# Two-layer trunk with token mixing, cross-attention and product-key expert layers

A Trainium2 kernel in raw Bass, and a series of changes to it. Each change is traced through the code, then its result is given.

Two layers each mix tokens, attend to a memory and add an expert layer, with the residual stream held in `xT`. An expert layer runs `TURNS` = 32 turns of `G` = 8 tokens: the pool gathers expert rows into `slot[j]`, the PE spreads a token through `x_turn` into `xb`, the DVE forms `dots`, the Activation engine makes `wts`, and the PE multiplies the second half of `slot[j]` into `po`. The DVE then adds `po` into eight columns of `xT`. Counting semaphores order the engines: `gathered`, `spread`, `dotted` and `weighed` link the steps of a token, while `expert_mm` (one count per token) and `added` (one per turn) release the buffers. The last of a token's eight matmuls carries the `expert_mm` increment, and the page "TensorE: Matmul & The Clock Gate" of the Trainium skill states that matmuls start and complete in program order, so one count covers all eight.

## The inputs

The reference program's inputs, by name, type and shape:

~~~text
x: float32 [1, 256, 1024]
mem: float32 [1, 256, 1024]
positions: int32 [1, 256]
ev_norm: float32 [1, 1024]
ev_w_in: float32 [1, 1024, 3088]
ev_gla_gate_up: float32 [1, 16, 256]
ev_gla_gate_b: float32 [1, 256]
ev_gla_out_norm: float32 [1, 128]
ev_w_out: float32 [1, 1024, 1024]
od_norm: float32 [1, 1024]
od_w_in: float32 [1, 1024, 2560]
od_q_norm: float32 [1, 64]
od_k_norm: float32 [1, 64]
od_conv_w: float32 [1, 4, 512]
od_conv_b: float32 [1, 512]
od_gate_a_w: float32 [1, 8, 64, 64]
od_gate_a_b: float32 [1, 512]
od_gate_x_w: float32 [1, 8, 64, 64]
od_gate_x_b: float32 [1, 512]
od_lambda: float32 [1, 512]
od_w_out: float32 [1, 1024, 1024]
xa_norm: float32 [2, 1024]
xa_mem_norm: float32 [2, 1024]
xa_wq: float32 [2, 1024, 512]
xa_wkv: float32 [2, 1024, 1024]
xa_q_norm: float32 [2, 128]
xa_k_norm: float32 [2, 128]
xa_wo: float32 [2, 512, 1024]
ffn_norm: float32 [2, 1024]
peer_wq: float32 [2, 1024, 2048]
peer_subkeys: float32 [2, 8, 2, 128, 128]
peer_u: float32 [2, 16384, 1024]
peer_v: float32 [2, 16384, 1024]
~~~

## The kernel

This version passes the check below. Parts that the changes do not touch are left out, as marked.

~~~python
import math
from contextlib import ExitStack
import concourse.bass as bass
import numpy as np
from concourse import mybir
D = 1024
T = 256
M = 256
P = 128
KC = D // P
TT = T // P
LAYERS = 2
BANKS = 8
BANK = 512
EPS = 1e-6
GLA_H, GLA_DK, GLA_DV, GLA_RANK, GLA_TAU = 4, 64, 128, 16, 16.0
GLA_CHUNK = 64
SB_H, SB_D = 8, 64
MO_H, MO_D = 8, 64
RG_W, RG_CONV, RG_C = 512, 4, 8.0
RG_B = 64
XA_H, XA_D = 4, 128
PE_H, PE_K, PE_KEYS, PE_DQ = 8, 16, 128, 128
EXPERTS = PE_KEYS * PE_KEYS
PAIRS = PE_H * PE_K
EV = dict(gq=0, gk=256, gv=512, gr=1024, gg=1536, sq=1552, sk=2064, sv=2576)
OD = dict(mq=0, mk=512, mv=1024, rx=1536, rg=2048)
RING = 4
BLOCK = 4096
VECS = {}
# ... lines 31 to 37 left out
NVEC = sum(n for _, n in VECS.values())
LEVELS = [P >> i for i in range(8)]
CONSTS = {}
# ... lines 41 to 44 left out
NCONST = sum(n for _, n in CONSTS.values())
G = 8
TURNS = T // G
def constants():
    c = np.zeros((P, NCONST), np.float32)
    def put(name, a):
        at, n = CONSTS[name]
        c[:, at:at + n] = np.asarray(a, np.float32).reshape(P, n)
# ... lines 53 to 71 left out
    def cols(w, at, n=512):
        return w[:, at:at + n].rearrange("(k p) n -> p k n", p=P)
    out = []
    def memory(l):
        out.append((f"xk{l}", cols(d[f"xa_wkv{l}"], 0), f"xk{l}.1"))
        out.append((f"xv{l}", cols(d[f"xa_wkv{l}"], 512), f"xv{l}.1"))
    def rest(l):
        out.append((f"xq{l}", cols(d[f"xa_wq{l}"], 0), f"xq{l}.1"))
        out.append((f"xo{l}", cols(d[f"xa_wo{l}"], 0, 1024), f"xo{l}.3"))
        for b in range(4):
            out.append((f"pq{l}{b}", cols(d[f"peer_wq{l}"], 512 * b), f"pq{l}.{2 * b + 1}"))
        out.append((f"sub{l}", d["subkeys"][l], f"ps{l}.7"))
# ... lines 84 to 106 left out
    def memory(l):
        jobs.extend([f"xk{l}.{i}" for i in range(2)] + [f"xkn{l}.{i}" for i in range(2)])
        jobs.extend(f"xv{l}.{i}" for i in range(2))
    def cross(l):
        jobs.append(f"norm_xa{l}")
        jobs.extend([f"xq{l}.{i}" for i in range(2)] + [f"xqn{l}.{i}" for i in range(2)])
        attention(f"xs{l}.", f"xt{l}.", f"xm{l}.", XA_H, 1)
        jobs.extend(f"xo{l}.{i}" for i in range(4))
    def peer(l):
        jobs.append(f"norm_ffn{l}")
        jobs.extend(f"pq{l}.{i}" for i in range(8))
        jobs.extend(f"ps{l}.{i}" for i in range(8))
        jobs.append(f"pt{l}")
# ... lines 120 to 142 left out
def trunk(nc, d, out_d):
    F, I32, U32 = mybir.dt.float32, mybir.dt.int32, mybir.dt.uint32
    ACT, ALU, AX = mybir.ActivationFunctionType, mybir.AluOpType, mybir.AxisListType
    X = AX.X
    JOB = psum_jobs()
    BLOCKS = weight_blocks(d)
    AT = {name: b for b, (name, _, _) in enumerate(BLOCKS)}
    with ExitStack() as ctx:
        def sb(name, shape, dt=F):
            return ctx.enter_context(nc.sbuf_tensor(name, shape, dt))
        def sem(name):
            return ctx.enter_context(nc.semaphore(name))
        xT = sb("xT", [P, KC, T])
        hT = sb("hT", [P, KC, T])
        memT = sb("memT", [P, KC, M])
        mixT = sb("mixT", [P, KC, T])
        sqb = sb("sqb", [P, KC * T])
        ring = sb("ring", [P, RING, BLOCK])
        arena = sb("arena", [P, 16384])
        vecs = sb("vecs", [P, NVEC])
        cst = sb("cst", [P, NCONST])
        w_gg = sb("w_gg", [P, KC, GLA_RANK])
        gate_up = sb("gate_up", [GLA_RANK, 2 * P])
        w_rg = sb("w_rg", [P, 2, 4, P])
        cosT = sb("cosT", [P, T])
        sinT = sb("sinT", [P, T])
        knT = sb("knT", [P, XA_H, M])
        vM = sb("vM", [P, 2, 512])
        red = sb("red", [P, T])
        rstd = sb("rstd", [P, T])
        small = sb("small", [P, 256])
        idxT = sb("idxT", [P, T], U32)
        gateT = sb("gateT", [P, T])
        idx_turn = sb("idx_turn", [P, G], U32)
        gate_turn = sb("gate_turn", [P, G])
        x_turn = sb("x_turn", [P, KC, G])
        dots = sb("dots", [P, G])
        gelus = sb("gelus", [P, G])
        wts = sb("wts", [P, G])
        ones_row = cst[:, CONSTS["ones"][0]:CONSTS["ones"][0] + 1].to_broadcast([P, T])
        def const(name):
            at, n = CONSTS[name]
            return cst[:, at:at + n]
        def vec(name):
            at, n = VECS[name]
            return vecs[:, at:at + n]
        ident, ones, head_ones = const("ident"), const("ones"), const("head_ones")
        def carve(at, *shape):
            n = 1
            for s in shape:
                n *= s
            assert at + n <= 16384
            v = arena[:, at:at + n]
            if len(shape) == 2:
                return v.rearrange("p (a b) -> p a b", b=shape[1])
            if len(shape) == 3:
                return v.rearrange("p (a b c) -> p a b c", b=shape[1], c=shape[2])
            if len(shape) == 4:
                return v.rearrange("p (a b c d) -> p a b c d", b=shape[1], c=shape[2], d=shape[3])
            return v
        gqk = carve(0, 4, T)
        gv = carve(1024, TT, 512)
        grT = carve(2048, 4, T)
        sqk = carve(3072, 8, T)
        sv = carve(5120, TT, 512)
        ggT = carve(6144, T)
        gy = carve(6400, 2, T)
# ... lines 210 to 241 left out
        s16 = carve(5120, TT, 16, PE_K)
        i16 = carve(5632, TT, 16, PE_K).bitcast(U32)
        i16f = carve(6144, TT, 16, PE_K)
        cand = carve(6656, PE_H, PE_K, PE_K)
        crep = carve(8704, PE_H, PE_K * PE_K)
        hot = carve(10752, PE_H, PE_K, PE_K)
        top = carve(12800, PE_H, PE_K)
        pos = carve(12928, PE_H, PE_K).bitcast(U32)
        pa = carve(13056, PE_H, PE_K).bitcast(U32)
        paf = carve(13184, 2, PE_H, PE_K)
        sel = carve(13440, 2, PE_H, PE_K)
# ... lines 253 to 256 left out
        psum = ctx.enter_context(nc.psum_tensor("psum", [P, BANKS, BANK], F))
# ... lines 258 to 298 left out
        mix_dve = sem("mix_dve")
        turn_idx = sem("turn_idx")
        slot_taken = sem("slot_taken")
        gathered = [sem(f"gathered{j}") for j in range(G)]
        turn_in = sem("turn_in")
# ... lines 304 to 306 left out
        weighed = sem("weighed")
        expert_mm = sem("expert_mm")
        added = sem("added")
        stored = sem("stored")
        block = ctx.enter_context(nc.Block())
        def full(eng, name):
            n = JOB[name]
            eng.wait_ge(psum_full[n % BANKS], n // BANKS + 1)
            return psum[:, n % BANKS, :]
        def bank_free(name):
            return psum_free[JOB[name] % BANKS]
        def copied(eng, *names):
            for name in names:
                n = JOB[name]
                eng.wait_ge(psum_free[n % BANKS], n // BANKS + 1)
        def parts(name, n):
            return [f"{name}{i}" for i in range(n)]
        def pairs(ap, n=T):
            return ap[:, 0:2 * n].rearrange("p (a t) -> p a t", t=n)
        NORM = {n: i + 1 for i, n in enumerate(["ev", "mem", "xa0", "ffn0", "od", "xa1", "ffn1"])}
        H = {n: i + 1 for i, n in enumerate(["ev", "xa0", "ffn0", "od", "xa1", "ffn1"])}
        HEAD = {"x0": 0, "m": XA_H, "x1": XA_H + MO_H}
        @block.sync
        def _(sp):
            sp.dma_start(xT[:], d["xT"]).then_inc(in_x, 16)
            sp.dma_start(cst[:], d["consts"]).then_inc(in_small, 16)
            sp.dma_start(vecs[:], d["vecs"]).then_inc(in_small, 16)
            sp.dma_start(w_gg[:], d["ev_w_in"][:, EV["gg"]:EV["gg"] + GLA_RANK]
                         .rearrange("(k p) n -> p k n", p=P)).then_inc(in_small, 16)
            sp.dma_start(gate_up[:], d["gate_up"]).then_inc(in_small, 16)
            def load(b):
                _, src, _ = BLOCKS[b]
                if b >= RING:
                    full(sp, BLOCKS[b - RING][2])
                dst = ring[:, b % RING, :]
                if len(src.shape) == 3:
                    dst = dst.rearrange("p (k n) -> p k n", n=src.shape[2])
                else:
                    dst = dst[:, 0:src.shape[1]]
                sp.dma_start(dst, src).then_inc(w_loaded[b % RING], 16)
            load(0)
            sp.dma_start(memT[:], d["memT"]).then_inc(in_mem, 16)
            for b in range(1, RING):
                load(b)
            sp.dma_start(w_rg[:], d["rg_gates"]).then_inc(in_mem, 16)
            sp.dma_start(sinT[:].bitcast(I32), d["positions"].to_broadcast([P, T])).then_inc(in_mem, 16)
            for b in range(RING, len(BLOCKS)):
                load(b)
            sp.wait_ge(added, LAYERS * TURNS)
            sp.dma_start(out_d, xT[:]).then_inc(stored, 16)
            sp.wait_ge(stored, 16)
        @block.tensor
        def _(pe):
            seen = [0]
            def job(name):
                n = JOB[name]
                assert n == seen[0], (name, n, seen[0])
                seen[0] += 1
                if n >= BANKS:
                    pe.wait_ge(psum_free[n % BANKS], n // BANKS)
                return psum[:, n % BANKS, :], psum_full[n % BANKS]
            def weights(name, shape3=None):
                b = AT[name]
                pe.wait_ge(w_loaded[b % RING], 16 * (b // RING + 1))
                n = shape3 or 512
                return ring[:, b % RING, :].rearrange("p (k n) -> p k n", n=n)
            def mm(out, lhsT, rhs, start=True, stop=True):
                return nc.tensor.matmul(out, lhsT, rhs, start=start, stop=stop)
            def features(name, w, col, rhs, nk=KC):
                o, done = job(name)
                for j in range(2):
                    for k in range(nk):
                        last = mm(o[:, j * T:(j + 1) * T], w[:, k, col + j * P:col + (j + 1) * P],
                                  rhs[:, k, :], k == 0, k == nk - 1)
                last.then_inc(done, 1)
                return last
            def rows(name, w, lhs, tile):
                o, done = job(name)
                for k in range(KC):
                    last = mm(o, lhs[:, k, tile * P:(tile + 1) * P], w[:, k, :], k == 0, k == KC - 1)
                last.then_inc(done, 1)
            def norm(name):
                pe.wait_ge(summed, NORM[name])
                o, done = job(f"norm_{name}")
                mm(o[:, 0:T], ones, red[:]).then_inc(done, 1)
# ... lines 392 to 450 left out
            def project_out(kind):
                for b in range(2):
                    w = weights(f"{kind}_out{b}")
                    for i in range(2):
                        features(f"{kind}_out{2 * b + i}", w, 2 * P * i, mixT)
            def peer(l):
                norm(f"ffn{l}")
                pe.wait_ge(h_ready, H[f"ffn{l}"])
                for b in range(4):
                    w = weights(f"pq{l}{b}")
                    for i in range(2):
                        features(f"pq{l}.{2 * b + i}", w, 2 * P * i, hT)
                b = AT[f"sub{l}"]
                pe.wait_ge(w_loaded[b % RING], 16 * (b // RING + 1))
                sub = ring[:, b % RING, 0:16 * PE_KEYS].rearrange("p (c n) -> p c n", n=PE_KEYS)
                copied(pe, *parts(f"pq{l}.", 8))
                for t in range(TT):
                    for g in range(4):
                        o, done = job(f"ps{l}.{4 * t + g}")
                        for c in range(4):
                            last = mm(o[:, c * P:(c + 1) * P], qpT[:, 4 * g + c, t * P:(t + 1) * P],
                                      sub[:, 4 * g + c, :])
                        last.then_inc(done, 1)
                pe.wait_ge(routed, l + 1)
                o, done = job(f"pt{l}")
                for t in range(TT):
                    nc.tensor.transpose(o[:, t * P:(t + 1) * P], eidx[:, t, :], ident)
                    last = nc.tensor.transpose(o[:, T + t * P:T + (t + 1) * P], gates[:, t, :], ident)
                last.then_inc(done, 1)
                copied(pe, f"pt{l}")
                at, turn_at = l * T, l * TURNS
                def spread_x(i, j):
                    if j >= 2:
                        pe.wait_ge(dotted, G * i + (at + j - 1))
                    for c in range(KC):
                        last = nc.tensor.transpose(xb[j % 2][:, c * P:(c + 1) * P],
                                                   x_turn[:, c, j:j + 1].to_broadcast([P, P]), ident)
                    last.then_inc(spread, 1)
                with pe.Fori(0, TURNS) as i:
                    pe.wait_ge(turn_in, 2 * i + (2 * turn_at + 2))
                    pe.wait_ge(added, i + turn_at)
                    spread_x(i, 0)
                    for j in range(G):
                        if j + 1 < G:
                            spread_x(i, j + 1)
                        pe.wait_ge(weighed, G * i + (at + j + 1))
                        for c in range(KC):
                            last = mm(po[:, c, j:j + 1], slot[j][:, D + c * P:D + (c + 1) * P], wts[:, j:j + 1])
                        last.then_inc(expert_mm, 1)
            pe.wait_ge(in_small, 64)
            norm("ev")
            norm("mem")
            pe.wait_ge(h_ready, H["ev"])
            w = weights("ev_qk")
            features("gq", w, 0, hT)
            features("gk", w, 256, hT)
            o, done = job("gg")
            for k in range(KC):
                last = mm(o[0:GLA_RANK, 0:T], w_gg[:, k, :], hT[:, k, :], k == 0, k == KC - 1)
            last.then_inc(done, 1)
            copied(pe, "gg")
            o, done = job("gate")
            for a in range(2):
                last = mm(o[:, a * T:(a + 1) * T], gate_up[:, a * P:(a + 1) * P], ggT[0:GLA_RANK, :])
            last.then_inc(done, 1)
            w = weights("ev_gv")
            rows("gv0", w, hT, 0)
            rows("gv1", w, hT, 1)
            for n in ("sq", "sk"):
                w = weights(f"ev_{n}")
                features(f"{n}0", w, 0, hT)
                features(f"{n}1", w, 256, hT)
            w = weights("ev_sv")
            rows("sv0", w, hT, 0)
            rows("sv1", w, hT, 1)
            w = weights("ev_gr")
            features("gr0", w, 0, hT)
            features("gr1", w, 256, hT)
            for li in range(len(LEVELS) + 1):
                if li == 0:
                    copied(pe, "gq", "gk")
                if li < len(LEVELS):
                    pe.wait_ge(level_in, li + 1)
# ... lines 534 to 637 left out
            def mo_flip(h):
                pe.wait_ge(probs_norm, HEAD["m"] + h + 1)
                o, done = job(f"mt{h}")
                for i in range(3):
                    last = nc.tensor.transpose(o[:, i * P:(i + 1) * P], mp[:, h % 2, i * P:(i + 1) * P], ident)
                last.then_inc(done, 1)
# ... lines 644 to 659 left out
        def _(act):
            count = [0]
            def link(ins):
                count[0] += 1
                ins.then_inc(act_chain, 1)
                act.wait_ge(act_chain, count[0])
            def fn(out, in_, f, **k):
                return nc.scalar.activation(out, in_, f, **k)
            def inv_root(out, sums, n):
                link(fn(out, sums, ACT.Ln, scale=1.0 / n, bias=EPS))
                return fn(out, out, ACT.Exp, scale=-0.5)
# ... lines 671 to 678 left out
            def square(name, src):
                if NORM[name] > 1:
                    act.wait_ge(summed, NORM[name] - 1)
                fn(sqb[:], src, ACT.Square).then_inc(squared, 1)
            def norm(name):
                o = full(act, f"norm_{name}")
                fn(rstd[:], o[:, 0:T], ACT.Ln, scale=1.0 / D, bias=EPS).then_inc(bank_free(f"norm_{name}"), 1)
                copied(act, f"norm_{name}")
                fn(rstd[:], rstd[:], ACT.Exp, scale=-0.5).then_inc(rstd_ready, 1)
            def project(names, dsts, scales=None):
                for i, (n, x) in enumerate(zip(names, dsts)):
                    copy_out(n, x, (scales or [1.0] * len(names))[i])
# ... lines 691 to 701 left out
            def memory(l):
                project([f"xk{l}.0", f"xk{l}.1"], [knT[:, 0:2, :], knT[:, 2:4, :]])
                head_norms(l, "xk", knT)
                project([f"xv{l}.0", f"xv{l}.1"], [vM[:, 0, :], vM[:, 1, :]])
            def cross(l):
                copied(act, *parts("ev_out" if l == 0 else "od_out", 4))
                square(f"xa{l}", xT[:].rearrange("p c t -> p (c t)"))
                norm(f"xa{l}")
                project([f"xq{l}.0", f"xq{l}.1"], [xqT[:, 0:2, :], xqT[:, 2:4, :]])
                head_norms(l, "xq", xqT)
                at = HEAD[f"x{l}"]
                def probs_of(h):
                    act.wait_ge(neg_max, at + h + 1)
                    o = full(act, f"xs{l}.{h}")
                    for q in range(TT):
                        ins = fn(xp[:, h % 2, q, :], o[:, q * M:(q + 1) * M], ACT.Exp, scale=XA_D ** -0.5,
                                 bias=small[:, 4 * (h % 2) + q:4 * (h % 2) + q + 1],
                                 accum_out=small[:, 4 * (h % 2) + 2 + q:4 * (h % 2) + 3 + q])
                        if q == 0:
                            link(ins)
                    ins.then_inc(bank_free(f"xs{l}.{h}"), 1)
                for h in range(XA_H + 2):
                    if h < XA_H:
                        probs_of(h)
                    if 0 <= h - 1 < XA_H:
                        copy_out(f"xt{l}.{h - 1}", xpt[:, (h - 1) % 2])
                    if h - 2 >= 0:
                        copy_out(f"xm{l}.{h - 2}", oT[:, h - 2, :])
            def peer(l):
                copied(act, *parts(f"xo{l}.", 4))
                square(f"ffn{l}", xT[:].rearrange("p c t -> p (c t)"))
                norm(f"ffn{l}")
                project([f"pq{l}.{i}" for i in range(8)], [qpT[:, 2 * i:2 * i + 2, :] for i in range(8)])
                for t in range(TT):
                    act.wait_ge(top_ready, TT * l + t + 1)
                    fn(top, top, ACT.Exp).then_inc(top_exp, 1)
                copied(act, f"pt{l}")
                at, turn_at = l * T, l * TURNS
                with act.Fori(0, TURNS) as i:
                    act.wait_ge(expert_mm, G * i + at)
                    nc.scalar.activation(gate_turn[:], gateT[:, bass.ds(i * G, G)], ACT.Copy).then_inc(turn_in, 1)
                    nc.scalar.activation(x_turn[:], hT[:, :, bass.ds(i * G, G)], ACT.Copy).then_inc(turn_in, 1)
                    act.wait_ge(turn_in, 2 * i + (2 * turn_at + 2))
                    for j in range(G):
                        act.wait_ge(dotted, G * i + (at + j + 1))
                        nc.scalar.activation(gelus[:, j:j + 1], dots[:, j:j + 1], ACT.Gelu).then_inc(gelu_done, 1)
                        act.wait_ge(gelu_done, G * i + (at + j + 1))
                        nc.scalar.activation(wts[:, j:j + 1], gelus[:, j:j + 1], ACT.Copy,
                                             scale=gate_turn[:, j:j + 1]).then_inc(weighed, 1)
            act.wait_ge(in_x, 16)
            square("ev", xT[:].rearrange("p c t -> p (c t)"))
            act.wait_ge(in_mem, 48)
            square("mem", memT[:].rearrange("p c t -> p (c t)"))
            norm("ev")
            act.wait_ge(h_ready, 1)
            norm("mem")
            project(["gq", "gk"], [gqk[:, 0:2, :], gqk[:, 2:4, :]], [GLA_DK ** -0.5, 1.0])
            copy_out("gg", ggT[0:GLA_RANK, :])
            copied(act, "gate")
            link(fn(gl, gy, ACT.Abs))
            link(fn(gl, gl, ACT.Exp, scale=-1.0))
            fn(gl, gl, ACT.Ln, bias=1.0).then_inc(gate_log, 1)
            project(["gv0", "gv1"], [gv[:, 0, :], gv[:, 1, :]])
            project(["sq0", "sq1"], [sqk[:, 0:2, :], sqk[:, 2:4, :]], [SB_D ** -0.5] * 2)
            for li, m in enumerate(LEVELS):
                act.wait_ge(dist_ready, li + 1)
                e = dec[:, li].rearrange("p a (n m) -> p (a n) m", m=2 * m)
                fn(e[:, :, m:], e[:, :, m:], ACT.Exp, scale=1.0 / GLA_TAU).then_inc(decay_ready, 1)
                fn(e[:, :, :m], e[:, :, :m], ACT.Exp, scale=-1.0 / GLA_TAU).then_inc(decay_ready, 1)
            project(["sk0", "sk1"], [sqk[:, 4:6, :], sqk[:, 6:8, :]])
            project(["sv0", "sv1"], [sv[:, 0, :], sv[:, 1, :]])
            project(["gr0", "gr1"], [grT[:, 0:2, :], grT[:, 2:4, :]])
            act.wait_ge(tables, 1)
# ... lines 775 to 783 left out
                o = full(act, f"glan{i}")
                r = sqb[:, 1024 + i * 512:1024 + (i + 1) * 512]
                fn(r, o, ACT.Ln, scale=1.0 / GLA_DV, bias=EPS).then_inc(bank_free(f"glan{i}"), 1)
                copied(act, f"glan{i}")
                fn(r, r, ACT.Exp, scale=-0.5).then_inc(gla_gate, 1)
            def sb_soften(h):
                o = full(act, f"sbz{h}")[:, 0:3 * P]
                if h >= 3:
                    act.wait_ge(sb_rem, h - 2)
                a = sb_abs[:, h % 3, :]
                link(fn(a, o, ACT.Abs))
                link(fn(a, a, ACT.Exp, scale=-1.0))
                fn(a, a, ACT.Ln, bias=1.0).then_inc(sb_soft, 1)
            def sb_weigh(h):
                o = full(act, f"sbr{h}")[:, 0:3 * P]
                if h >= 3 and (h - 3) % 2 == 0:
                    act.wait_ge(sb_mixed, (h - 3) // 2 + 1)
                fn(sb_w[:, h % 3, :], o, ACT.Exp).then_inc(bank_free(f"sbr{h}"), 1)
            for h in range(SB_H + 2):
                if h < SB_H:
                    sb_soften(h)
                if 0 <= h - 1 < SB_H:
                    sb_weigh(h - 1)
                if h - 2 >= 0 and (h - 2) % 2:
                    copy_out(f"sbo{(h - 2) // 2}", mixT[:, 4 + (h - 2) // 2, :])
            act.wait_ge(gla_out, 1)
            memory(0)
            cross(0)
            peer(0)
            l1 = small[:, 16:20]
            link(fn(l1, vec("lam"), ACT.Abs))
            link(fn(l1, l1, ACT.Exp, scale=-1.0))
            fn(l1, l1, ACT.Ln, bias=1.0).then_inc(lam_a, 1)
            act.wait_ge(added, TURNS)
            square("od", xT[:].rearrange("p c t -> p (c t)"))
            norm("od")
            act.wait_ge(summed, NORM["od"])
            for i in range(4):
                copy_out(f"mqk{i}", mqk[:, 2 * i:2 * i + 2, :])
                copied(act, f"mqk{i}")
                fn(sqb[:, i * 512:(i + 1) * 512], mqk[:, 2 * i:2 * i + 2, :].rearrange("p a t -> p (a t)"),
                   ACT.Square).then_inc(mo_sq, 1)
            for i in range(4):
                o = full(act, f"mqkn{i}")
                r = sqb[:, i * 512:(i + 1) * 512]
                fn(r, o, ACT.Ln, scale=1.0 / MO_D, bias=EPS).then_inc(bank_free(f"mqkn{i}"), 1)
                copied(act, f"mqkn{i}")
                fn(r, r, ACT.Exp, scale=-0.5).then_inc(mo_rstd, 1)
            project(["mv0", "mv1", "rx0", "rx1", "rg0", "rg1"],
                    [mv[:, 0, :], mv[:, 1, :], rxT[:, 0:2, :], rxT[:, 2:4, :], rgT[:, 0:2, :], rgT[:, 2:4, :]])
            act.wait_ge(lam_b, 1)
            for c in range(4):
                o = full(act, f"rgate{c}")
                for j in range(2):
                    ins = fn(gax[:, c, j, :], o[:, j * T:(j + 1) * T], ACT.Exp, scale=-1.0,
                             bias=small[:, 24 + 4 * j + c:25 + 4 * j + c])
                    if j == 0:
                        link(ins)
                ins.then_inc(bank_free(f"rgate{c}"), 1)
            def mo_probs(h):
                act.wait_ge(neg_max, HEAD["m"] + h + 1)
                s = ms_sb[:, h % 2, :]
                b = 4 * (h % 2)
                link(fn(mp[:, h % 2, 0:P], s[:, 0:P], ACT.Exp, scale=MO_D ** -0.5, bias=small[:, b:b + 1],
                        accum_out=small[:, b + 2:b + 3]))
                fn(mp[:, h % 2, P:3 * P], s[:, P:3 * P], ACT.Exp, scale=MO_D ** -0.5,
                   bias=small[:, b + 1:b + 2], accum_out=small[:, b + 3:b + 4]).then_inc(probs, 1)
            def mo_flipped(h):
                if h >= 2 and h % 2 == 0:
                    act.wait_ge(mo_mixed, h // 2)
                copy_out(f"mt{h}", mpt[:, h % 2, :])
# ... lines 855 to 871 left out
        def _(dve):
            V = nc.vector
            count = [0]
            def step(ins):
                count[0] += 1
                ins.then_inc(dve_chain, 1)
            def settle():
                dve.wait_ge(dve_chain, count[0])
            def link(ins):
                step(ins)
                settle()
            def norm(name, src, gain, dst, ready):
                dve.wait_ge(squared, NORM[name])
                V.tensor_reduce(red[:], sqb[:].rearrange("p (c t) -> p t c", t=T), X, ALU.add).then_inc(summed, 1)
                dve.wait_ge(rstd_ready, NORM[name])
                if name == "mem":
                    link(V.tensor_tensor(dst, src, rstd[:].rearrange("p (a t) -> p a t", a=1).to_broadcast([P, KC, T]), ALU.mult))
                    return
                for c in range(KC):
                    ins = V.scalar_tensor_tensor(dst[:, c, :], src[:, c, :], gain[:, c:c + 1], rstd[:], ALU.mult, ALU.mult)
                    if c < KC - 1:
                        step(ins)
                ins.then_inc(ready, 1)
            def residual(names):
                for i, name in enumerate(names):
                    o = full(dve, name)
                    x2 = xT[:, 2 * i:2 * i + 2, :]
                    V.tensor_tensor(x2, x2, pairs(o), ALU.add).then_inc(bank_free(name), 1)
# ... lines 900 to 918 left out
                def maxima(h):
                    o = full(dve, f"xs{l}.{h}")
                    b = 4 * (h % 2)
                    link(V.tensor_reduce(small[:, 8 + b:10 + b], pairs(o, M), X, ALU.max))
                    V.tensor_scalar(small[:, b:b + 2], small[:, 8 + b:10 + b], -(XA_D ** -0.5), None, ALU.mult)\
                        .then_inc(neg_max, 1)
# ... lines 925 to 940 left out
            def peer(l):
                norm(f"ffn{l}", xT, vec(f"ffn_norm{l}"), hT, h_ready)
                NEG = -3.0e38
# ... lines 944 to 996 left out
                    i2 = i16f[:, t].rearrange("p (h c) k -> p h c k", c=2)
                    for c in range(2):
                        for h in range(PE_H):
                            step(V.tensor_tensor(hot[:, h], paf[:, c, h].rearrange("p (k o) -> p k o", o=1).to_broadcast([P, PE_K, PE_K]),
                                                 iota, ALU.is_equal))
                        settle()
                        for h in range(PE_H):
                            step(V.tensor_tensor(hot[:, h], hot[:, h], i2[:, h, c, :].rearrange("p (o k) -> p o k", o=1)
                                                 .to_broadcast([P, PE_K, PE_K]), ALU.mult))
                        settle()
                        link(V.tensor_reduce(sel[:, c], hot, X, ALU.add))
                    e_ = eidx[:, t].rearrange("p (h k) -> p h k", k=PE_K)
                    link(V.scalar_tensor_tensor(e_, sel[:, 0], float(PE_KEYS), sel[:, 1], ALU.mult, ALU.add))
                    link(V.tensor_scalar(e_, e_, float(l * EXPERTS), None, ALU.add))
                    dve.wait_ge(top_exp, TT * l + t + 1)
                    link(V.tensor_reduce(small[:, 48:56], top, X, ALU.add))
                    link(V.reciprocal(small[:, 56:64], small[:, 48:56]))
                    ins = V.tensor_tensor(gates[:, t].rearrange("p (h k) -> p h k", k=PE_K), top,
                                          small[:, 56:64].rearrange("p (h o) -> p h o", o=1).to_broadcast([P, PE_H, PE_K]), ALU.mult)
                    if t < TT - 1:
                        link(ins)
                ins.then_inc(routed, 1)
                o = full(dve, f"pt{l}")
                step(V.tensor_copy(idxT[:], o[:, 0:T]))
                V.tensor_copy(gateT[:], o[:, T:2 * T]).then_inc(bank_free(f"pt{l}"), 1)
                at, turn_at = l * T, l * TURNS
                with dve.Fori(0, TURNS) as i:
                    for j in range(G):
                        dve.wait_ge(gathered[j], 16 * i + 16 * (turn_at + 1))
                        dve.wait_ge(spread, G * i + (at + j + 1))
                        V.tensor_tensor_reduce(out=junk, in0=slot[j][:, 0:D], in1=xb[j % 2], scale=1.0, scalar=0.0,
                                               op0=ALU.mult, op1=ALU.add, accum_out=dots[:, j:j + 1]).then_inc(dotted, 1)
                        dve.wait_ge(dotted, G * i + (at + j + 1))
                    dve.wait_ge(expert_mm, G * i + (at + G))
                    xs = xT[:, :, bass.ds(i * G, G)]
                    V.tensor_tensor(xs, xs, po, ALU.add).then_inc(added, 1)
                dve.wait_ge(added, (l + 1) * TURNS)
            dve.wait_ge(in_small, 64)
            dve.wait_ge(in_x, 16)
            step(V.memset(qs, 0.0))
            step(V.memset(ks, 0.0))
            step(V.memset(attn, 0.0))
            norm("ev", xT, vec("ev_norm"), hT, h_ready)
            dve.wait_ge(in_mem, 48)
            norm("mem", memT[:], None, memT[:], None)
            ang, kk = cosT[:], red[:]
            tmp = rstd[:]
            link(V.tensor_copy(ang, sinT[:].bitcast(I32)))
            link(V.tensor_scalar(ang, ang, const("inv_freq"), None, ALU.mult))
            link(V.tensor_scalar(kk, ang, 1.0 / (2 * math.pi), 12582912.0, ALU.mult, ALU.add))
            link(V.tensor_scalar(kk, kk, 12582912.0, None, ALU.subtract))
            c1 = 6.28125
            c2 = float(np.float32(np.floor((2 * math.pi - c1) * 2 ** 21) / 2 ** 21))
            c3 = 2 * math.pi - c1 - c2
            for c_ in (c1, c2, c3):
                link(V.scalar_tensor_tensor(ang, kk, -c_, ang, ALU.mult, ALU.add))
            link(V.tensor_scalar(sinT[:], ang, 3.1415925, -3.1415925, ALU.min, ALU.max))
            link(V.tensor_scalar(ang, ang, math.pi / 2, None, ALU.add))
            link(V.tensor_scalar(tmp, ang, math.pi, None, ALU.is_gt))
            link(V.scalar_tensor_tensor(ang, tmp, -2 * math.pi, ang, ALU.mult, ALU.add))
            V.tensor_scalar(ang, ang, 3.1415925, -3.1415925, ALU.min, ALU.max).then_inc(tables, 1)
            o = full(dve, "gate")
            step(V.tensor_scalar(gy[:, 0, :], o[:, 0:T], vec("gate_b")[:, 0:1], None, ALU.add))
            V.tensor_scalar(gy[:, 1, :], o[:, T:2 * T], vec("gate_b")[:, 1:2], None, ALU.add)\
                .then_inc(bank_free("gate"), 1)
            dve.wait_ge(gate_log, 1)
            link(V.scalar_tensor_tensor(gl, gy, 0.0, gl, ALU.min, ALU.subtract))
            for a in range(2):
                step(V.tensor_tensor_scan(gy[:, a, :], ones_row, gl[:, a, :], 0.0, ALU.mult, ALU.add))
            settle()
# ... lines 1067 to 1105 left out
            level_scores(len(LEVELS))
            dve.sem_inc(scores_in, 1)
            def sb_remain(h):
                o = full(dve, f"sbz{h}")[:, 0:3 * P]
# ... lines 1110 to 1117 left out
            def sb_mask(h):
                copied(dve, f"sbr{h}")
                w_ = sb_w[:, h % 3, :]
                V.scalar_tensor_tensor(w_, w_, 1.0, const("past"), ALU.min, ALU.mult).then_inc(sb_wt, 1)
# ... lines 1122 to 1179 left out
            for c in range(4):
                link(V.tensor_scalar(la[:, c, :], gax[:, c, 0, :], small[:, 20 + c:21 + c], None, ALU.mult))
            dve.sem_inc(decay_log, 1)
            dve.wait_ge(conv_ready, 4)
            link(V.tensor_tensor(xcT, xcT, gax[:, :, 1, :], ALU.mult))
# ... lines 1185 to 1192 left out
                    .then_inc(neg_max, 1)
            def mo_div(h):
                dve.wait_ge(probs, h + 1)
                b = 4 * (h % 2)
                link(V.reciprocal(small[:, b + 2:b + 4], small[:, b + 2:b + 4]))
                step(V.tensor_scalar(mp[:, h % 2, 0:P], mp[:, h % 2, 0:P], small[:, b + 2:b + 3], None, ALU.mult))
                V.tensor_scalar(mp[:, h % 2, P:3 * P], mp[:, h % 2, P:3 * P], small[:, b + 3:b + 4], None, ALU.mult)\
                    .then_inc(probs_norm, 1)
            for h in range(MO_H + 1):
                if h < MO_H:
                    mo_max(h)
                if h >= 1:
                    mo_div(h - 1)
            dve.wait_ge(decay_act, 1)
            link(V.tensor_scalar(rden, th, -1.0, 1.0, ALU.mult, ALU.add))
            link(V.reciprocal(rden, rden))
            link(V.scalar_tensor_tensor(th, th, -2.0, rden, ALU.mult, ALU.mult))
            dve.sem_inc(root_in, 1)
            dve.wait_ge(root_out, 1)
            link(V.tensor_tensor(xcT, xcT, th, ALU.mult))
            for c in range(4):
                step(V.tensor_tensor_scan(rden[:, c, :], ra[:, c, :], xcT[:, c, :], 0.0, ALU.mult, ALU.add))
            settle()
            dve.wait_ge(rg_gelu, 1)
            V.tensor_tensor(mixT[:, 4:8, :], rden, rgT, ALU.mult).then_inc(mix_dve, 1)
            copied(dve, *parts("mm", 4))
            memory(1)
            head_norm(1, "xk", knT)
            residual([f"od_out{i}" for i in range(4)])
            cross(1)
            peer(1)
        @block.gpsimd
        def _(pool):
            def take(j):
                nc.gpsimd.indirect_dma_start(slot[j], None, d["experts"],
                                             bass.IndirectOffsetOnAxis(ap=idx_turn[:, j:j + 1], axis=0))\
                    .then_inc(gathered[j], 16)
            for l in range(LAYERS):
                at, turn_at = l * T, l * TURNS
                copied(pool, f"pt{l}")
                nc.gpsimd.tensor_copy(idx_turn[:], idxT[:, 0:G]).then_inc(turn_idx, 1)
                pool.wait_ge(turn_idx, turn_at + 1)
                for j in range(G):
                    take(j)
                with pool.Fori(1, TURNS) as i:
                    for j in range(G):
                        pool.wait_ge(gathered[j], 16 * i + 16 * turn_at)
                    nc.gpsimd.tensor_copy(idx_turn[:], idxT[:, bass.ds(i * G, G)]).then_inc(turn_idx, 1)
                    pool.wait_ge(turn_idx, i + (turn_at + 1))
                    for j in range(G):
                        pool.wait_ge(expert_mm, G * i + (at + j + 1 - G))
                        pool.sem_inc(slot_taken, 1)
                        take(j)
def kernel(**inputs):
    from concourse import bacc
    from concourse.bass_utils import run_bass_kernel_spmd
    a = {k: np.asarray(v) for k, v in inputs.items()}
    def columns(v, n=P):
        return np.ascontiguousarray(v.reshape(-1, n).T)
    def transposed(x):
        return np.ascontiguousarray(x.T.reshape(-1, P, x.shape[0]).transpose(1, 0, 2))
    vecs = np.zeros((P, NVEC), np.float32)
    def put(name, v):
        at, n = VECS[name]
        vecs[:, at:at + n] = v
    put("ev_norm", columns(a["ev_norm"][0]))
    put("od_norm", columns(a["od_norm"][0]))
    for l in range(LAYERS):
        put(f"xa_norm{l}", columns(a["xa_norm"][l]))
        put(f"xa_mem_norm{l}", columns(a["xa_mem_norm"][l]))
        put(f"ffn_norm{l}", columns(a["ffn_norm"][l]))
        put(f"xa_q_norm{l}", columns(a["xa_q_norm"][l]))
        put(f"xa_k_norm{l}", columns(a["xa_k_norm"][l]))
    put("gate_b", columns(a["ev_gla_gate_b"][0]))
    put("gla_out_norm", columns(a["ev_gla_out_norm"][0]))
    put("mo_q_norm", columns(np.concatenate([a["od_q_norm"][0]] * 2)))
    put("mo_k_norm", columns(np.concatenate([a["od_k_norm"][0]] * 2)))
    cw = a["od_conv_w"][0].reshape(RG_CONV, 4, P)
    put("conv_w", cw.transpose(2, 1, 0).reshape(P, 4 * RG_CONV))
    put("conv_b", columns(a["od_conv_b"][0]))
    put("gate_a_b", columns(a["od_gate_a_b"][0]))
    put("gate_x_b", columns(a["od_gate_x_b"][0]))
    put("lam", columns(a["od_lambda"][0]))
    rg = np.zeros((P, 2, 4, P), np.float32)
    for i, name in enumerate(("od_gate_a_w", "od_gate_x_w")):
        for b in range(8):
            r = slice(64 * (b % 2), 64 * (b % 2) + 64)
            rg[r, i, b // 2, r] = a[name][0, b]
    sub = a["peer_subkeys"].reshape(LAYERS, 16, PE_KEYS, PE_DQ).transpose(0, 3, 1, 2)
    arrays = {
        "xT": transposed(a["x"][0]), "memT": transposed(a["mem"][0]),
        "positions": np.ascontiguousarray(a["positions"]),
        "consts": constants(), "vecs": vecs, "rg_gates": rg,
        "gate_up": np.ascontiguousarray(a["ev_gla_gate_up"][0]),
        "ev_w_in": np.ascontiguousarray(a["ev_w_in"][0]), "ev_w_out": np.ascontiguousarray(a["ev_w_out"][0]),
        "od_w_in": np.ascontiguousarray(a["od_w_in"][0]), "od_w_out": np.ascontiguousarray(a["od_w_out"][0]),
        "subkeys": np.ascontiguousarray(sub).reshape(LAYERS, PE_DQ, 16 * PE_KEYS),
        "experts": np.concatenate([a["peer_u"].reshape(-1, D), a["peer_v"].reshape(-1, D)], 1),
    }
    for l in range(LAYERS):
        for name in ("xa_wq", "xa_wkv", "xa_wo", "peer_wq"):
            arrays[f"{name}{l}"] = np.ascontiguousarray(a[name][l])
    nc = bacc.Bacc("TRN2", target_bir_lowering=False, num_devices=1)
    d = {n: nc.dram_tensor(f"in_{n}", x.shape, mybir.dt.from_np(x.dtype), kind="ExternalInput").ap()
         for n, x in arrays.items()}
    out_d = nc.dram_tensor("out_0", (P, KC, T), mybir.dt.float32, kind="ExternalOutput").ap()
    trunk(nc, d, out_d)
    r = run_bass_kernel_spmd(nc, [{f"in_{n}": x for n, x in arrays.items()}], core_ids=[0])
    y = r.results[0]["out_0"]
    return np.ascontiguousarray(y.transpose(1, 0, 2).reshape(D, T).T).reshape(1, T, D)
~~~

## The check

Each version is built for the chip and then run in the instruction-level simulator with its race detector on. The run must end, and the outputs must be finite and agree with the reference within bounds. A version can fail by a data race (a PSUM bank conflict among them), a semaphore race, a deadlock, NaN or inf, wrong values, a read of memory that it has not written, or a refusal by the build. The simulator fills memory that was never written with NaN and refuses most reads of bytes that still belong to an earlier tile.

## Change 1, to the kernel above

~~~diff
--- before.py
+++ after.py
@@ -352,7 +352,7 @@
             sp.dma_start(sinT[:].bitcast(I32), d["positions"].to_broadcast([P, T])).then_inc(in_mem, 16)
             for b in range(RING, len(BLOCKS)):
                 load(b)
-            sp.wait_ge(added, LAYERS * TURNS)
+            sp.wait_ge(added, LAYERS * TURNS + 1)
             sp.dma_start(out_d, xT[:]).then_inc(stored, 16)
             sp.wait_ge(stored, 16)
         @block.tensor
@@ -488,7 +488,7 @@
                     last.then_inc(spread, 1)
                 with pe.Fori(0, TURNS) as i:
                     pe.wait_ge(turn_in, 2 * i + (2 * turn_at + 2))
-                    pe.wait_ge(added, i + turn_at)
+                    pe.wait_ge(added, i + (turn_at + 1))
                     spread_x(i, 0)
                     for j in range(G):
                         if j + 1 < G:
@@ -497,6 +497,7 @@
                         for c in range(KC):
                             last = mm(po[:, c, j:j + 1], slot[j][:, D + c * P:D + (c + 1) * P], wts[:, j:j + 1])
                         last.then_inc(expert_mm, 1)
+            pe.sem_inc(expert_mm, 1)
             pe.wait_ge(in_small, 64)
             norm("ev")
             norm("mem")
@@ -738,7 +739,7 @@
                 copied(act, f"pt{l}")
                 at, turn_at = l * T, l * TURNS
                 with act.Fori(0, TURNS) as i:
-                    act.wait_ge(expert_mm, G * i + at)
+                    act.wait_ge(expert_mm, G * i + (at + 1))
                     nc.scalar.activation(gate_turn[:], gateT[:, bass.ds(i * G, G)], ACT.Copy).then_inc(turn_in, 1)
                     nc.scalar.activation(x_turn[:], hT[:, :, bass.ds(i * G, G)], ACT.Copy).then_inc(turn_in, 1)
                     act.wait_ge(turn_in, 2 * i + (2 * turn_at + 2))
@@ -814,7 +815,7 @@
             link(fn(l1, vec("lam"), ACT.Abs))
             link(fn(l1, l1, ACT.Exp, scale=-1.0))
             fn(l1, l1, ACT.Ln, bias=1.0).then_inc(lam_a, 1)
-            act.wait_ge(added, TURNS)
+            act.wait_ge(added, TURNS + 1)
             square("od", xT[:].rearrange("p c t -> p (c t)"))
             norm("od")
             act.wait_ge(summed, NORM["od"])
@@ -1027,10 +1028,11 @@
                         V.tensor_tensor_reduce(out=junk, in0=slot[j][:, 0:D], in1=xb[j % 2], scale=1.0, scalar=0.0,
                                                op0=ALU.mult, op1=ALU.add, accum_out=dots[:, j:j + 1]).then_inc(dotted, 1)
                         dve.wait_ge(dotted, G * i + (at + j + 1))
-                    dve.wait_ge(expert_mm, G * i + (at + G))
+                    dve.wait_ge(expert_mm, G * i + (at + G + 1))
                     xs = xT[:, :, bass.ds(i * G, G)]
                     V.tensor_tensor(xs, xs, po, ALU.add).then_inc(added, 1)
-                dve.wait_ge(added, (l + 1) * TURNS)
+                dve.wait_ge(added, (l + 1) * TURNS + 1)
+            dve.sem_inc(added, 1)
             dve.wait_ge(in_small, 64)
             dve.wait_ge(in_x, 16)
             step(V.memset(qs, 0.0))
@@ -1240,7 +1242,7 @@
                     nc.gpsimd.tensor_copy(idx_turn[:], idxT[:, bass.ds(i * G, G)]).then_inc(turn_idx, 1)
                     pool.wait_ge(turn_idx, i + (turn_at + 1))
                     for j in range(G):
-                        pool.wait_ge(expert_mm, G * i + (at + j + 1 - G))
+                        pool.wait_ge(expert_mm, G * i + (at + j + 2 - G))
                         pool.sem_inc(slot_taken, 1)
                         take(j)
 def kernel(**inputs):
~~~

The change adds one increment of `expert_mm` at the head of the PE program and one of `added` at the head of the DVE program, and raises the waits on both by one. Two things are to be checked: whether every wait on `expert_mm` and `added` still names the same turn's event, and whether both added increments are reached without depending on a wait that needs them.

With the new increment, the PE's group for slot `j` of turn `i` brings `expert_mm` to `G * i + at + j + 2`. The Activation engine's `G * i + (at + 1)` names the end of turn `i - 1`, the DVE's `G * i + (at + G + 1)` the turn's eighth group, and the pool's `G * i + (at + j + 2 - G)` group `j` of turn `i - 1`.

The add of turn `i` brings `added` to `i + turn_at + 2`. The PE's `i + (turn_at + 1)` names the add before the turn; the DVE asks for 33 and 65, the Activation engine for 33, the sync engine for 65. Layer 0 leaves 257 and 33, the first thresholds of layer 1. Every wait names its old event.

`pe.sem_inc(expert_mm, 1)` and `dve.sem_inc(added, 1)` stand in front of each engine's `wait_ge(in_small, 64)`, at the head of its program, so neither depends on any wait. In the first turn the Activation engine needs `expert_mm` at 1 and the PE needs `added` at 1, and both are there.

Verdict: it passes the check.

Result: the version passed the check.

## Change 2, on top of change 1

~~~diff
--- before.py
+++ after.py
@@ -173,7 +173,7 @@
         small = sb("small", [P, 256])
         idxT = sb("idxT", [P, T], U32)
         gateT = sb("gateT", [P, T])
-        idx_turn = sb("idx_turn", [P, G], U32)
+        idx_turn = sb("idx_turn", [P, 2, G], U32)
         gate_turn = sb("gate_turn", [P, G])
         x_turn = sb("x_turn", [P, KC, G])
         dots = sb("dots", [P, G])
@@ -1225,26 +1225,34 @@
             peer(1)
         @block.gpsimd
         def _(pool):
-            def take(j):
+            def take(j, odd):
                 nc.gpsimd.indirect_dma_start(slot[j], None, d["experts"],
-                                             bass.IndirectOffsetOnAxis(ap=idx_turn[:, j:j + 1], axis=0))\
+                                             bass.IndirectOffsetOnAxis(ap=idx_turn[:, odd, j:j + 1], axis=0))\
                     .then_inc(gathered[j], 16)
             for l in range(LAYERS):
                 at, turn_at = l * T, l * TURNS
                 copied(pool, f"pt{l}")
-                nc.gpsimd.tensor_copy(idx_turn[:], idxT[:, 0:G]).then_inc(turn_idx, 1)
-                pool.wait_ge(turn_idx, turn_at + 1)
+                nc.gpsimd.tensor_copy(idx_turn[:, 0, :], idxT[:, 0:G]).then_inc(turn_idx, 1)
+                nc.gpsimd.tensor_copy(idx_turn[:, 1, :], idxT[:, G:2 * G]).then_inc(turn_idx, 1)
+                pool.wait_ge(turn_idx, turn_at + 2)
                 for j in range(G):
-                    take(j)
-                with pool.Fori(1, TURNS) as i:
-                    for j in range(G):
-                        pool.wait_ge(gathered[j], 16 * i + 16 * turn_at)
-                    nc.gpsimd.tensor_copy(idx_turn[:], idxT[:, bass.ds(i * G, G)]).then_inc(turn_idx, 1)
-                    pool.wait_ge(turn_idx, i + (turn_at + 1))
+                    take(j, 0)
+                def turn(i, odd):
                     for j in range(G):
                         pool.wait_ge(expert_mm, G * i + (at + j + 2 - G))
                         pool.sem_inc(slot_taken, 1)
-                        take(j)
+                        take(j, odd)
+                def next_indices(i, odd):
+                    for j in range(G):
+                        pool.wait_ge(gathered[j], 16 * i + 16 * turn_at)
+                    nc.gpsimd.tensor_copy(idx_turn[:, odd, :], idxT[:, bass.ds(i * G + G, G)]).then_inc(turn_idx, 1)
+                    pool.wait_ge(turn_idx, i + (turn_at + 2))
+                with pool.Fori(0, TURNS // 2 - 1) as n:
+                    turn(2 * n + 1, 1)
+                    next_indices(2 * n + 1, 0)
+                    turn(2 * n + 2, 0)
+                    next_indices(2 * n + 2, 1)
+                turn(TURNS - 1, 1)
 def kernel(**inputs):
     from concourse import bacc
     from concourse.bass_utils import run_bass_kernel_spmd
~~~

The change gives `idx_turn` two halves, copies each turn's indices one turn ahead, and unrolls the pool loop by two around `turn` and `next_indices`. Two things are to be checked: whether each half of `idx_turn` is rewritten only after the gathers reading it have landed, and whether the `turn_idx` and `expert_mm` thresholds match the counts reached in every turn of both layers.

`turn(2 * n + 1, 1)` gathers through half 1; `next_indices(2 * n + 1, 0)` then writes half 0, last used by turn `2 * n`. Its wait on each `gathered[j]` is `16 * i + 16 * turn_at` with `i` = `2 * n + 1`, so turns 0 to `2 * n` have landed: `take(j)` of turn `2 * n + 1` was issued after group `j` of turn `2 * n`, which needed that turn's gather, so the newer gather cannot fill the count in its place. With `i` = `2 * n + 2` the same wait protects half 1. Layer 1's first two copies follow `copied(pool, f"pt{l}")`, and the DVE frees that bank after its layer 0 loop, which waited for all 32 gathers of every slot.

`turn_idx` gains 2 at the head and 30 in 15 trips, so 32 per layer, equal to `TURNS`. After the copy in `next_indices` it stands at `i + (turn_at + 2)`, the awaited value. That copy reads turn `i + 1`'s columns, which end at 256 for `i` = 30.

`turn` runs for 1 to 31 with `G * i + (at + j + 2 - G)`. Given the head increment, that is group `j` of turn `i - 1`, the slot's last reader.

Verdict: it passes the check.

Result: the version passed the check.

## Change 3, on top of change 1

~~~diff
--- before.py
+++ after.py
@@ -739,7 +739,7 @@
                 copied(act, f"pt{l}")
                 at, turn_at = l * T, l * TURNS
                 with act.Fori(0, TURNS) as i:
-                    act.wait_ge(expert_mm, G * i + (at + 1))
+                    act.wait_ge(expert_mm, G * i + at)
                     nc.scalar.activation(gate_turn[:], gateT[:, bass.ds(i * G, G)], ACT.Copy).then_inc(turn_in, 1)
                     nc.scalar.activation(x_turn[:], hT[:, :, bass.ds(i * G, G)], ACT.Copy).then_inc(turn_in, 1)
                     act.wait_ge(turn_in, 2 * i + (2 * turn_at + 2))
~~~

The change lowers the wait on `expert_mm` at the head of the Activation engine's turn loop by one, while the PE program's initial increment stays. Two things are to be checked: whether the last read of `gate_turn` in the previous turn is ordered before its rewrite, and whether the PE's transposes of `x_turn` are complete before `x_turn` is rewritten.

The last read of `gate_turn` in turn 0 is the `ACT.Copy` with `scale=gate_turn[:, j:j + 1]` at `j` = 7, which raises `weighed` to 8. The Activation engine's turn loop has no wait on `weighed`; the PE waits on it, before group 7. In turn 1 the lowered wait is `G * i + at` = 8, and the head increment plus groups 0 to 6 already make 8. Group 6 waited for `weighed` at 7, so the reads of columns 0 to 6 are ordered and the read of column 7 is not. The rewrite of `gate_turn` can therefore start while the read of column 7 is unfinished: the Trainium skill's page "ScalarE: Activation LUTs" says back-to-back ACTIVATEs overlap, and issue order alone is no completion. The write races with that read.

`x_turn` is read by `spread_x`, whose last transpose for `j` = 7 raises `spread` to 8. The DVE waits for that before the dot product that raises `dotted` to 8, and the Activation engine waited for `dotted` at 8 inside turn 0. The transposes are complete, so `x_turn` is safe; `gate_turn` alone is exposed.

Verdict: it fails with a data race.

Result: the version failed with a data race.

~~~text
RaceCondition: Single-core race (core 0)
WRITE(gate_turn) without proper synchronization with prior op READ(gate_turn) which is Activation instruction #153, but this WRITE is only synchronized with Activation instructions through #152.
Prior Instruction I-2510 : ACT Activation wait:S[gelu_done]>=R[Activation_tmp_2505] out=[dt.float32@wts_set+7:[[8, 128], [1, 1]]] in=[dt.float32@gelus_set+7:[[8, 128], [1, 1]], 0, dt.float32@gate_turn_set+7:[[8, 128], [1, 1]], 0] func=ActivationFunctionType.Copy  update:S[weighed]++1
Current Instruction I-2454 : ACT Activation out=[dt.float32@gate_turn_set:[[8, 128], [1, 8]]] in=[dt.float32@gateT_set:R[Activation_tmp_2452][[256, 128], [1, 8]], 0, 1, 0] func=ActivationFunctionType.Copy  update:S[turn_in]++1
~~~

## Change 4, on top of change 1

~~~diff
--- before.py
+++ after.py
@@ -352,7 +352,7 @@
             sp.dma_start(sinT[:].bitcast(I32), d["positions"].to_broadcast([P, T])).then_inc(in_mem, 16)
             for b in range(RING, len(BLOCKS)):
                 load(b)
-            sp.wait_ge(added, LAYERS * TURNS + 1)
+            sp.wait_ge(added, LAYERS * TURNS)
             sp.dma_start(out_d, xT[:]).then_inc(stored, 16)
             sp.wait_ge(stored, 16)
         @block.tensor
~~~

The change lowers the sync engine's final wait on `added` by one, to `LAYERS * TURNS`, while the DVE program's initial increment of `added` stays. Two things are to be checked: whether the store to `out_d` starts only after the last turn's add into `xT` has completed, and whether the final wait on `stored` still covers the whole output transfer.

`V.tensor_tensor(xs, xs, po, ALU.add).then_inc(added, 1)` runs once per turn, 64 times over two layers of 32 turns. `dve.sem_inc(added, 1)` at the head keeps the count one above the number of adds, so it ends at 65. `sp.wait_ge(added, LAYERS * TURNS)` asks for 64, which is reached after 63 adds: all of layer 0 and turns 0 to 30 of layer 1. Turn 31 still has to write columns 248 to 255 of `xT`, and no line between the wait and the store names that add. The store reads the whole of `xT` while the DVE is free to write those columns, so `out_d` can receive eight tokens without their last expert sum.

The store raises `stored` by 16, and the Trainium skill's page "DMA: Bandwidth & Descriptors" states that only the full 16 means all data landed. `sp.wait_ge(stored, 16)` asks for the full 16 and covers the transfer. It stands behind the transfer on the sync engine and holds back no DVE write, so the unordered read of `xT` remains.

Verdict: it fails with a data race.

Result: the version failed with a data race.

~~~text
RaceCondition: Single-core race (core 0)
WRITE(xT) without proper synchronization with prior op READ(xT) that updates stored to 16, but this WRITE only waited on stored >= 0. The prior op is SDMA packets on HWDGE queue of SP (qSPDynamicHW) engines 0,1,2,3,4,5,6,7,8,9,10,11,12,13,14,15 (#41 on engine 0).
Prior Instruction I-123 :  SP DMACopy wait:S[added]>=64 out=[dt.float32@out_0_set:[[2048, 128], [1, 2048]]] in=[dt.float32@xT_set:[[2048, 128], [1, 2048]]] queue=qSPDynamicHW mode=Copy oob_is_err=True cce_op=AluOpType.bypass single_packet=False ant_dge_precooked=True  update:S[stored]+=16
[cut]
~~~

## Change 5, to the kernel above

~~~diff
--- before.py
+++ after.py
@@ -1240,7 +1240,7 @@
                     nc.gpsimd.tensor_copy(idx_turn[:], idxT[:, bass.ds(i * G, G)]).then_inc(turn_idx, 1)
                     pool.wait_ge(turn_idx, i + (turn_at + 1))
                     for j in range(G):
-                        pool.wait_ge(expert_mm, G * i + (at + j + 1 - G))
+                        pool.wait_ge(expert_mm, G * i + (at + j + 2 - G))
                         pool.sem_inc(slot_taken, 1)
                         take(j)
 def kernel(**inputs):
~~~

The change raises by one the count of `expert_mm` that the pool waits for before each `take(j)` in its turn loop. Two things are to be checked: whether the wait for the last `j` can be met before `slot[G - 1]` is gathered for that turn, and whether each wait still covers the matmuls that read `slot[j]` in the previous turn.

For `j` = 7 the new threshold is `G * i + (at + 7 + 2 - G)` = `G * i + at + 1`, which is group 0 of the same turn `i`. That group needs `weighed` for `j` = 0, hence `dotted` for `j` = 0, hence `gathered[0]` and `spread` for `j` = 0. `take(0)` was issued seven takes earlier, with threshold `G * i + at + 2 - G`, group 1 of turn `i - 1`. The PE's waits on `turn_in` and `added` at the head of turn `i` rest on the groups and the add of turn `i - 1`. Before group 0 the PE transposes only for `j` = 0 and 1, and `spread_x` waits on `dotted` only from `j` = 2. The DVE forms its dot products in order of `j`, so `dots[:, 0:1]` does not need `slot[7]`. Takes 0 to 6 ask for at most `G * i + at`, all within turn `i - 1`. No circle forms.

Group `j` of turn `i - 1` leaves the count at `G * i + at + j + 1 - G`, and the pool now waits for one more. Those matmuls are covered. The DVE's read of `slot[j][:, 0:D]` comes before them through `dotted` and `weighed`, so it is covered too.

Verdict: it passes the check.

Result: the version passed the check.

## Change 6, on top of change 2

~~~diff
--- before.py
+++ after.py
@@ -815,7 +815,7 @@
             link(fn(l1, vec("lam"), ACT.Abs))
             link(fn(l1, l1, ACT.Exp, scale=-1.0))
             fn(l1, l1, ACT.Ln, bias=1.0).then_inc(lam_a, 1)
-            act.wait_ge(added, TURNS + 1)
+            act.wait_ge(added, TURNS)
             square("od", xT[:].rearrange("p c t -> p (c t)"))
             norm("od")
             act.wait_ge(summed, NORM["od"])
~~~

The change lowers by one the Activation engine's wait on `added` before `square("od", ...)`, while the DVE program's initial increment of `added` stays. Two things are to be checked: whether the first layer's last add into `xT` has completed before `square` reads `xT`, and whether every earlier reader of `sqb` has finished before `square` overwrites it.

In layer 0's expert turns the DVE adds into `xT` 32 times, each of these adds raising `added` by one, on top of the 1 from `dve.sem_inc(added, 1)`. `act.wait_ge(added, TURNS)` asks for 32, which is 1 plus 31 adds: turns 0 to 30. Turn 31's add writes columns 248 to 255 after `expert_mm` reaches 257, that is after group 7. The Activation engine's own last act in that turn is to raise `weighed` for `j` = 7, on which group 7 still waits. The steps on `l1` that follow read `vecs` and `small` and write `small`. So `square("od", ...)` may read all of `xT` before or during that add: a read and a write of the same columns with nothing between them. Stale columns give eight tokens a wrong sum of squares.

The other place is closed. `square("ffn0", ...)` filled `sqb` before, and the reduction in the DVE's `norm` read it, raising `summed` to 4. `NORM["od"]` is 5, so `square` waits for `summed` at 4 before it overwrites `sqb`. The unordered access is to `xT`.

Verdict: it fails with a data race.

Result: the version failed with a data race.

~~~text
RaceCondition: Single-core race (core 0)
WRITE(xT) without proper synchronization with prior op READ(xT) which is Activation instruction #715, but this WRITE is only synchronized with Activation instructions through #711.
Prior Instruction I-2520 : ACT Activation wait:S[summed]>=4 out=[dt.float32@sqb_set:[[2048, 128], [1, 2048]]] in=[dt.float32@xT_set:[[2048, 128], [1, 2048]], 0, 1, 0] func=ActivationFunctionType.Square  update:S[squared]++1
Current Instruction I-3670 : DVE TensorTensor out=[dt.float32@xT_set:R[DVE_tmp_3673][[2048, 128], [256, 8], [1, 8]]] in=[dt.float32@xT_set:R[DVE_tmp_3673][[2048, 128], [256, 8], [1, 8]], dt.float32@psum_set+2048:[[4096, 128], [1, 64]]] op=AluOpType.add  update:S[added]++1
~~~

## Change 7, to the kernel above

~~~diff
--- before.py
+++ after.py
@@ -488,7 +488,7 @@
                     last.then_inc(spread, 1)
                 with pe.Fori(0, TURNS) as i:
                     pe.wait_ge(turn_in, 2 * i + (2 * turn_at + 2))
-                    pe.wait_ge(added, i + turn_at)
+                    pe.wait_ge(added, i + (turn_at + 1))
                     spread_x(i, 0)
                     for j in range(G):
                         if j + 1 < G:
~~~

The change raises by one the PE's wait on `added` at the head of each expert turn, and adds no increment of that semaphore. Two things are to be checked: whether the count named in each turn can be reached without work that the PE issues after the wait, and whether `po` has been read by the DVE before the turn's matmuls overwrite it.

`added` starts at 0, and the printed increment is the DVE's `V.tensor_tensor(xs, xs, po, ALU.add).then_inc(added, 1)` at the end of a turn. In layer 0, turn 0, the PE now asks for `i + (turn_at + 1)` = 1, the add of that very turn. That add stands behind `dve.wait_ge(expert_mm, G * i + (at + G))`, a count of 8, and all eight groups come after the PE's wait.

The circle closes sooner still. The PE stands before `spread_x(i, 0)`, so `spread` stays 0. The DVE waits for `spread` at 1 before its first dot product, so `dotted` stays 0. The Activation engine has raised `turn_in` to 2 and waits for `dotted` at 1. The pool, in turn 1, waits for `expert_mm` at 1. Nobody can raise `added`.

As for `po`, its reader in turn `i - 1` is the add that brings `added` to `i + turn_at`. A wait for one more includes that read, so no matmul could overwrite `po` early. The order is stricter than `po` needs, and the first turn never gets past it.

Verdict: it deadlocks.

Result: the version deadlocked.

~~~text
DeadlockException: Deadlock detected!
simulate(): machine quiescent with 41 timeline(s) still parked — deadlock:
  core 0 I-1041: parked on DeviceAcquire { device: Engine { engine: PE, component: WAIT_STAGE }, role: OTHER, parts: DeviceParts { mask: 65535, mode: 0 } }
  core 0 I-1041: parked on SemWait { wait: SyncWait { sync_type: semaphore, id: 182, ant_name: Some("added"), wait_mode: sem_ge_reg, wait_value: None, wait_reg: Some("PE_tmp_1038") }, receive_overhead_ns: 29 }
  core 0 I-1042: parked on DeviceAcquire { device: Engine { engine: PE, component: WAIT_STAGE }, role: OTHER, parts: DeviceParts { mask: 65535, mode: 0 } }
  core 0 I-1043: parked on DeviceAcquire { device: Engine { engine: PE, component: WAIT_STAGE }, role: OTHER, parts: DeviceParts { mask: 65535, mode: 0 } }
[cut]
~~~

## Change 8, to the kernel above

~~~diff
--- before.py
+++ after.py
@@ -738,7 +738,7 @@
                 copied(act, f"pt{l}")
                 at, turn_at = l * T, l * TURNS
                 with act.Fori(0, TURNS) as i:
-                    act.wait_ge(expert_mm, G * i + at)
+                    act.wait_ge(expert_mm, G * i + (at + 1))
                     nc.scalar.activation(gate_turn[:], gateT[:, bass.ds(i * G, G)], ACT.Copy).then_inc(turn_in, 1)
                     nc.scalar.activation(x_turn[:], hT[:, :, bass.ds(i * G, G)], ACT.Copy).then_inc(turn_in, 1)
                     act.wait_ge(turn_in, 2 * i + (2 * turn_at + 2))
~~~

The change raises by one the Activation engine's wait on `expert_mm` at the head of each expert turn, and adds no increment of that semaphore. Two things are to be checked: whether earlier uses of `gate_turn` and `x_turn` are complete when the wait passes, and whether the awaited matmul can be issued before that turn's `turn_in` and `weighed` increments.

All groups before turn `i` bring `expert_mm` to `G * i + at`. The last of them waits for the `weighed` increment of the final `gate_turn` read, and the transposes of `x_turn` precede it in the PE's program. A wait for `G * i + (at + 1)` includes all of these, and in layer 0, turn 0, there is no earlier use in the turn loop. Were the wait to pass, both buffers would be free to rewrite.

In that first turn, however, the threshold is 1 and `expert_mm` is 0. The first increment comes from group 0 of turn 0 on the PE. The PE's turn opens with `pe.wait_ge(turn_in, 2 * i + (2 * turn_at + 2))`, a count of 2, and both increments of `turn_in` stand behind the Activation engine's new wait, as does the `weighed` increment that group 0 also needs. The Activation engine waits for the PE's matmul, and the PE waits for the Activation engine's copies. The DVE then waits for `spread` at 1 and the pool for `expert_mm` at 1, and neither can raise either count.

Verdict: it deadlocks.

Result: the version deadlocked.

~~~text
DeadlockException: Deadlock detected!
simulate(): machine quiescent with 7 timeline(s) still parked — deadlock:
  Core 0: PE waits for ACT, ACT waits for PE.
  The program has branches, so an instruction said to be still to come may never run.
  Core 0: PE is stuck at I-1038 (EventSemaphore, just before kernel.py:486): turn_in (Sem176) is 0 and must be >= 2. ACT I-2453 (Activation, kernel.py:742) would add 1, but comes 2 instructions after I-4727, where ACT is stuck; 3 more instructions would add to it.
  Core 0: ACT is stuck at I-4727 (FusedRegOps, just before kernel.py:742): expert_mm (Sem181) is 0 and must be >= 1. PE I-1067 (Matmult, kernel.py:374) would add 1, but comes 25 instructions after I-1038, where PE is stuck; 15 more instructions would add to it.
[cut]
~~~
